# Second-half adaLN modulation (gt1, sh2, sc2, gt2) moved from TensorE accumulation to VectorE partial sums with a ones-matmul reduction, spread over both retention loops

A Trainium2 kernel in Tile, reviewed for correctness before it was run.

## The reference

~~~python
import jax, jax.numpy as jnp
from jax import lax
import numpy as np
D_MODEL = 1024
BATCH = 1
SEQ = 2048
DEPTH = 1
DEC_BATCH = 1
DEC_SEQ = 256
PAST_LEN = 128
MIX_WIDTH = D_MODEL
FNET_WIDTH = D_MODEL // 2
FNET_GROUPS = 4
FNET_GROUP_DIM = FNET_WIDTH // FNET_GROUPS
RET_WIDTH = MIX_WIDTH - FNET_WIDTH
RET_HEADS = 4
RET_HEAD_DIM = RET_WIDTH // RET_HEADS
D_FF = 4 * D_MODEL
CHUNK = 128
ROPE_BASE = 10000.0
EPS = 1e-6
N_MOD = 6
IN_WIDTH = FNET_WIDTH + 4 * RET_WIDTH
SPLITS = (FNET_WIDTH, FNET_WIDTH + RET_WIDTH, FNET_WIDTH + 2 * RET_WIDTH, FNET_WIDTH + 3 * RET_WIDTH)
DECAY_OFFSET_FWD = 0.0
DECAY_OFFSET_BWD = 0.5
kernel_name = "hymba_fnet_retnet_adaln_encoder"
def rmsnorm(x, g):
    xf = x.astype(jnp.float32)
    y = xf * lax.rsqrt(jnp.mean(xf * xf, axis=-1, keepdims=True) + EPS)
    return (y * g.astype(jnp.float32)).astype(x.dtype)
def modulate(h, shift, scale):
    return h * (1.0 + scale[:, None, :]) + shift[:, None, :]
def rotary(x):
    S = x.shape[1]
    half = x.shape[-1] // 2
    inv = ROPE_BASE ** (-jnp.arange(half, dtype=jnp.float32) / half)
    ang = jnp.arange(S, dtype=jnp.float32)[:, None] * inv[None, :]
    cos = jnp.cos(ang)[None, :, None, :]
    sin = jnp.sin(ang)[None, :, None, :]
    xf = x.astype(jnp.float32)
    x1, x2 = xf[..., :half], xf[..., half:]
    return jnp.concatenate([x1 * cos - x2 * sin, x1 * sin + x2 * cos], axis=-1)
def log_gammas(offset):
    return jnp.log1p(-jnp.exp2(-5.0 - offset - jnp.arange(RET_HEADS, dtype=jnp.float32)))
def retention_chunkwise(q, k, v, log_g, strict):
    B, S, H, Dh = q.shape
    N = S // CHUNK
    qc = q.reshape(B, N, CHUNK, H, Dh)
    kc = k.reshape(B, N, CHUNK, H, Dh)
    vc = v.reshape(B, N, CHUNK, H, Dh)
    pos = jnp.arange(CHUNK, dtype=jnp.float32)
    diff = pos[:, None] - pos[None, :]
    mask = (diff > 0) if strict else (diff >= 0)
    decay = jnp.where(mask[None], jnp.exp(log_g[:, None, None] * jnp.maximum(diff, 0.0)[None]), 0.0)
    scores = jnp.einsum('bnihd,bnjhd->bnhij', qc, kc) * decay[None, None]
    inner = jnp.einsum('bnhij,bnjhe->bnihe', scores, vc)
    zeta = jnp.exp(log_g[:, None] * (CHUNK - 1.0 - pos)[None])
    kv = jnp.einsum('bnjhd,hj,bnjhe->bnhde', kc, zeta, vc)
    chunk_decay = jnp.exp(log_g * CHUNK)[None, :, None, None]
    def step(state, kv_n):
        return state * chunk_decay + kv_n, state
    _, prev = lax.scan(step, jnp.zeros((B, H, Dh, Dh), q.dtype), jnp.moveaxis(kv, 1, 0))
    prev = jnp.moveaxis(prev, 0, 1)
    xi = jnp.exp(log_g[:, None] * (pos + 1.0)[None])
    cross = jnp.einsum('bnihd,hi,bnhde->bnihe', qc, xi, prev)
    return (inner + cross).reshape(B, S, H, Dh)
def hybrid_mixer(h, w_in, w_fnet, w_out):
    B, S, _ = h.shape
    proj = h @ w_in
    u, q, k, v, g = jnp.split(proj, SPLITS, axis=-1)
    ug = u.reshape(B, S, FNET_GROUPS, FNET_GROUP_DIM).astype(jnp.float32)
    f = jnp.fft.fft2(ug, axes=(1, 3), norm='ortho').real
    f = jnp.einsum('bsgc,gcd->bsgd', f.astype(h.dtype), w_fnet).reshape(B, S, FNET_WIDTH)
    q = rotary(q.reshape(B, S, RET_HEADS, RET_HEAD_DIM))
    k = rotary(k.reshape(B, S, RET_HEADS, RET_HEAD_DIM)) * (RET_HEAD_DIM ** -0.5)
    v = v.reshape(B, S, RET_HEADS, RET_HEAD_DIM).astype(jnp.float32)
    fwd = retention_chunkwise(q, k, v, log_gammas(DECAY_OFFSET_FWD), False)
    bwd = jnp.flip(retention_chunkwise(jnp.flip(q, 1), jnp.flip(k, 1), jnp.flip(v, 1),
                                       log_gammas(DECAY_OFFSET_BWD), True), axis=1)
    r = fwd + bwd
    r = r * lax.rsqrt(jnp.mean(r * r, axis=-1, keepdims=True) + EPS)
    r = r.reshape(B, S, RET_WIDTH).astype(h.dtype) * jax.nn.silu(g)
    return jnp.concatenate([f, r], axis=-1) @ w_out
def encoder_layer(x, c, ada_w, ada_b, norm_mix, w_in, w_fnet, w_out, norm_mlp, w_mlp_in, w_mlp_out):
    mod = jax.nn.silu(c) @ ada_w + ada_b
    sh1, sc1, gt1, sh2, sc2, gt2 = jnp.split(mod, N_MOD, axis=-1)
    h = modulate(rmsnorm(x, norm_mix), sh1, sc1)
    x = x + gt1[:, None, :] * hybrid_mixer(h, w_in, w_fnet, w_out)
    h = modulate(rmsnorm(x, norm_mlp), sh2, sc2)
    x = x + gt2[:, None, :] * (jnp.square(jax.nn.relu(h @ w_mlp_in)) @ w_mlp_out)
    return x
def run_trunk(x, c, ada_w, ada_b, norm_mix, w_in, w_fnet, w_out, norm_mlp, w_mlp_in, w_mlp_out, norm_final):
    for l in range(DEPTH):
        x = encoder_layer(x, c, ada_w[l], ada_b[l], norm_mix[l], w_in[l], w_fnet[l], w_out[l],
                          norm_mlp[l], w_mlp_in[l], w_mlp_out[l])
    return rmsnorm(x, norm_final)
def setup_inputs(seed: int = 0) -> dict:
    key = jax.random.key(seed)
    ks = jax.random.split(key, 16)
    f32 = jnp.float32
    nrm = lambda k, shape, s: jax.random.normal(k, shape, f32) * s
    return {
        "x_prompt": nrm(ks[0], (BATCH, SEQ, D_MODEL), 1.0),
        "x_sample": nrm(ks[1], (DEC_BATCH, DEC_SEQ, D_MODEL), 1.0),
        "c_prompt": nrm(ks[2], (BATCH, D_MODEL), 1.0),
        "c_sample": nrm(ks[3], (DEC_BATCH, D_MODEL), 1.0),
        "ada_w": nrm(ks[4], (DEPTH, D_MODEL, N_MOD * D_MODEL), 0.5 * D_MODEL ** -0.5),
        "ada_b": nrm(ks[5], (DEPTH, N_MOD * D_MODEL), 0.02),
        "norm_mix": 1.0 + nrm(ks[6], (DEPTH, D_MODEL), 0.02),
        "w_in": nrm(ks[7], (DEPTH, D_MODEL, IN_WIDTH), D_MODEL ** -0.5),
        "w_fnet": nrm(ks[8], (DEPTH, FNET_GROUPS, FNET_GROUP_DIM, FNET_GROUP_DIM), FNET_GROUP_DIM ** -0.5),
        "w_out": nrm(ks[9], (DEPTH, MIX_WIDTH, D_MODEL), MIX_WIDTH ** -0.5),
        "norm_mlp": 1.0 + nrm(ks[10], (DEPTH, D_MODEL), 0.02),
        "w_mlp_in": nrm(ks[11], (DEPTH, D_MODEL, D_FF), D_MODEL ** -0.5),
        "w_mlp_out": nrm(ks[12], (DEPTH, D_FF, D_MODEL), D_FF ** -0.5),
        "norm_final": 1.0 + nrm(ks[13], (D_MODEL,), 0.02),
    }
def reference(x_prompt, x_sample, c_prompt, c_sample, ada_w, ada_b, norm_mix, w_in, w_fnet, w_out,
              norm_mlp, w_mlp_in, w_mlp_out, norm_final):
    y_prompt = run_trunk(x_prompt, c_prompt, ada_w, ada_b, norm_mix, w_in, w_fnet, w_out,
                         norm_mlp, w_mlp_in, w_mlp_out, norm_final)
    y_sample = run_trunk(x_sample, c_sample, ada_w, ada_b, norm_mix, w_in, w_fnet, w_out,
                         norm_mlp, w_mlp_in, w_mlp_out, norm_final)
    return (y_prompt, y_sample)
_drawn_inputs = setup_inputs
def setup_inputs(seed=0):
    import zlib
    import numpy as np
    out = dict(_drawn_inputs(seed))
    spreads = {}
    factors = {'norm_mix': 8.0, 'norm_mlp': 6.355, 'norm_final': 2.75}
    for name, (base, spread) in spreads.items():
        noise = np.random.default_rng([zlib.crc32(name.encode()), seed]).standard_normal(out[name].shape)
        drawn = base * np.exp(spread * noise) if base else spread * noise
        out[name] = __import__('jax').numpy.asarray(drawn.astype(out[name].dtype))
    for name, factor in factors.items():
        out[name] = (out[name] * factor).astype(out[name].dtype)
    return out
~~~

## The kernel before

This version passed the check below.

Parts that the change does not touch are left out, as marked.

~~~python
import math
from contextlib import ExitStack
import numpy as np
import concourse.bass as bass
import concourse.tile as tile
from concourse import mybir
from concourse._compat import with_exitstack
F32 = mybir.dt.float32
F32R = mybir.dt.float32r
AF = mybir.ActivationFunctionType
ALU = mybir.AluOpType
P = 128
D = 1024
KD = 8
FF = 4096
NP = 16
NS = 2
NT = NP + NS
H = 4
EPS = 1e-6
SLOTS = {"V": 8, "F": 12, "W0": 8, "W1": 8, "S": 13, "G": 4, "H": 4, "PA": 3, "PB": 3, "PC": 2}
STEPS = (("A11", "B11", "X"), ("A12", "B21", "Y"), ("S2", "T2", "X"), ("S1", "T1", "Z"),
         ("S3", "T3", "X"), ("S4", "B22", "Z"), ("A22", "T4", "X"))
@with_exitstack
def encoder(ctx: ExitStack, tc: tile.TileContext, a):
    nc = tc.nc
    act, dve, pool, pe, sp = nc.scalar, nc.vector, nc.gpsimd, nc.tensor, nc.sync
    cp = ctx.enter_context(tc.tile_pool(name="cp", bufs=1))
    sm = ctx.enter_context(tc.tile_pool(name="sm", bufs=4))
    def open_pools(side, names):
        return {n: tc.alloc_tile_pool(name=n, bufs=1, side=side, reuse_waits="tile") for n in names}
    def open_psum(names):
        return {n: tc.alloc_tile_pool(name="ps" + n, bufs=1, space=bass.MemoryType.PSUM, reuse_waits="tile")
# ... lines 34 to 38 left out
    pad = tc.alloc_tile_pool(name="pad", bufs=1, side="right")
    pad.tile([P, 24], F32, name="pad")
    sl = open_pools("left", "VF")
    sr = open_pools("right", ("W1", "H", "G", "W0", "S"))
    ps = open_psum(("PC", "PB", "PA"))
    pools = {**sl, **sr}
    def nm(s):
        counter[0] += 1
        return f"{s}{counter[0]}"
    def t4(name, tag, dt=F32):
        return pools[tag].tile([P, 1024], dt, tag=tag, name=nm(name), bufs=SLOTS[tag])
    def t2(name, tag="G"):
        return pools[tag].tile([P, 512], F32, tag=tag, name=nm(name), bufs=SLOTS[tag])
    def tps(name, tag="PB"):
        return ps[tag].tile([P, 512], F32, tag=tag, name=nm(name), bufs=SLOTS[tag])
    def tsm(shape, name="sm", dt=F32):
        return sm.tile(shape, dt, tag=name, name=nm(name))
    def dram(shape, name):
        return tc.dram_tile(shape, F32, name=nm(name))
    def split(src, hi, lo):
        act.copy(hi, src)
        dve.tensor_tensor(out=lo, in0=src, in1=hi.bitcast(F32), op=ALU.subtract)
    def mm(out, l, r, first, last):
        pe.matmul(out, l, r, start=first, stop=last)
    def three(f, ks, by_k=False):
        ks = list(ks)
        todo = [(p_, k) for k in ks for p_ in range(3)] if by_k else [(p_, k) for p_ in range(3) for k in ks]
        for n, (p_, k) in enumerate(todo):
            f(p_, k, n == 0, n == len(todo) - 1)
    ident = cp.tile([P, P], F32, name="ident")
    zc = cp.tile([P, 8], F32, name="zc")
    mhalf = cp.tile([P, 4], F32, name="mhalf")
    dve.memset(mhalf, -0.5)
    aff = cp.tile([P, 4, 2, KD], F32, name="aff")
    def rstd_from(ss, n, scale):
        v = tsm([P, 4], "rv")
        pool.tensor_scalar(out=v[:, :n], in0=ss[:, :n], scalar1=scale, scalar2=EPS,
                           op0=ALU.mult, op1=ALU.add)
        r = tsm([P, 4], "rr")
        pool.tensor_tensor(out=r[:, :n], in0=v[:, :n], in1=mhalf[:, :n], op=ALU.pow)
        return r
    ada_view = a["ada_w"][0].rearrange("(k p) n -> p k n", p=P)
    def ada_load(bt, k, tag):
        out = []
        for hf in range(2):
            t = t4("ada", tag)
            c0 = bt * 2048 + hf * 1024
            sp.dma_start(out=t, in_=ada_view[:, k, c0:c0 + 1024])
            out.append(t)
        return out
    w_in_v = a["w_in"][0].rearrange("(k p) n -> p k n", p=P)
    def load_w_in(c0, tag, w=None, kks=range(4), rtag="S"):
        hi, lo = w or ([], [])
        for kk in kks:
            raw = t4("raw", rtag)
            sp.dma_start(out=raw.rearrange("p (k n) -> p k n", k=2),
                         in_=w_in_v[:, 2 * kk:2 * kk + 2, c0:c0 + 512])
            h = t4("whi", tag, F32R)
            l = t4("wlo", tag, F32R)
            split(raw, h, l)
            hi += [h[:, 0:512], h[:, 512:1024]]
            lo += [l[:, 0:512], l[:, 512:1024]]
        return hi, lo
    def seq(t):
        return 0 if t < NP else 1
    def xrows(n, t):
        if t < NP:
            return a[n + "_prompt"][0, t * P:(t + 1) * P, :]
        return a[n + "_sample"][0, (t - NP) * P:(t - NP + 1) * P, :]
    def norm_scale(x, junk):
        ss = tsm([P, 4], "ss")
        act.activation(junk, x, AF.Square, accum_out=ss[:, 0:1])
        return rstd_from(ss, 1, 1.0 / D)
    def affine_T(xs, ia, s, h, tag="PB"):
        for half in range(2):
            tp = tps("tp", tag)
            for i in range(4):
                k = 4 * half + i
                pe.transpose(tp[:, i * P:(i + 1) * P], xs[:, k * P:(k + 1) * P], ident)
            for i in range(4):
                k = 4 * half + i
                o, p_ = h[:, k * P:(k + 1) * P], tp[:, i * P:(i + 1) * P]
                sc, bi = aff[:, ia, s, k:k + 1], aff[:, ia + 1, s, k:k + 1]
                if i == 3:
                    dve.tensor_scalar(out=o, in0=p_, scalar1=sc, scalar2=bi, op0=ALU.mult, op1=ALU.add)
                else:
                    act.activation(o, p_, AF.Identity, scale=sc, bias=bi)
    hd = {}
    xt = {}
# ... lines 128 to 131 left out
    def prep_a(t):
        x = xt[t]
        hh_[t] = t4("hhi", "S", F32R)
        r = norm_scale(x, hh_[t])
        dve.tensor_scalar(out=x, in0=x, scalar1=r[:, 0:1], scalar2=None, op0=ALU.mult)
    def tp_half(t, half):
        tp = tps("tp")
        for i in range(4):
            k = 4 * half + i
            pe.transpose(tp[:, i * P:(i + 1) * P], xt[t][:, k * P:(k + 1) * P], ident)
        return tp
    def prep_half(t, half, tp, on_act, lo):
        h, hi = xt[t], hh_[t]
        for i in range(4):
            k = 4 * half + i
            o, p_ = h[:, k * P:(k + 1) * P], tp[:, i * P:(i + 1) * P]
            sc, bi = aff[:, 0, seq(t), k:k + 1], aff[:, 1, seq(t), k:k + 1]
            if on_act:
                act.activation(o, p_, AF.Identity, scale=sc, bias=bi)
            else:
                dve.tensor_scalar(out=o, in0=p_, scalar1=sc, scalar2=bi, op0=ALU.mult, op1=ALU.add)
        c = slice(half * 512, half * 512 + 512)
        split(h[:, c], hi[:, c], lo[:, c])
    def proj_half(o, hl, w, half):
        hi, lo = hl
        whi, wlo = w
        three(lambda p_, k, first, last: mm(o, (hi, hi, lo)[p_][:, k * P:(k + 1) * P], (whi, wlo, whi)[p_][k],
                                            first and half == 0, last and half == 1),
              range(4 * half, 4 * half + 4))
    def prep_b(t):
        h = xt.pop(t)
        hi = hh_.pop(t)
        affine_T(h, 0, seq(t), h)
        hd[t] = dram([P, D], "hd")
# ... lines 166 to 169 left out
    def proj(hl, w):
        o = tps("proj", "PA")
        hi, lo = hl
        whi, wlo = w
        three(lambda p_, k, first, last: mm(o, (hi, hi, lo)[p_][:, k * P:(k + 1) * P], (whi, wlo, whi)[p_][k],
                                            first, last), range(KD))
        return o
    def heads(x):
        return x.rearrange("p (h d) -> p h d", h=H)
    def rotary(src, t, out):
        rp = sm.tile([P, 256], F32, tag="rope", name=nm("rope"), bufs=2)
        tt = t if t < NP else t - NP
        sp.dma_start(out=rp, in_=a["c_rope"][tt * P:(tt + 1) * P, :])
        tmp = t2("rt", "H")
        cosb = rp[:, 0:P].unsqueeze(1).to_broadcast([P, H, P])
        sinb = rp[:, P:2 * P].rearrange("p (c d) -> p c d", c=2).unsqueeze(1).to_broadcast([P, H, 2, 64])
        sw = src.rearrange("p (h c d) -> p h c d", h=H, c=2)[:, :, ::-1, :]
        dve.tensor_tensor(out=tmp.rearrange("p (h c d) -> p h c d", h=H, c=2), in0=sw, in1=sinb, op=ALU.mult)
        dve.tensor_tensor(out=heads(out), in0=heads(src), in1=cosb, op=ALU.mult)
        dve.tensor_tensor(out=out, in0=out, in1=tmp, op=ALU.add)
    def add(o, x, y):
# ... lines 191 to 193 left out
    def sadd(o, x, c, y, op=ALU.add):
        dve.scalar_tensor_tensor(out=o, in0=x, scalar=c, in1=y, op0=ALU.mult, op1=op)
    def pair(name):
        t = t4(name, "F")
# ... lines 198 to 249 left out
        ):
            z, w = zpair(d)
            sadd(z, gx, cx, x)
            sadd(w, gy, cy, y, op)
        z, w = zpair(4)
        sub(z, ss_[0][0], ss_[2][0])
        sub(w, ss_[1][0], ss_[3][0])
        p_, q_ = pair("pq")
        sub(p_, ss_[1][1], ss_[3][1])
        add(q_, ss_[1][1], ss_[3][1])
        for d, c, op in ((2, C2, ALU.add), (6, -C2, ALU.subtract)):
            z, w = zpair(d)
            sadd(z, p_, c, ss_[0][1])
            sadd(w, q_, C2, ss_[2][1], op)
    order = [17, 16]
    for b in range(7, -1, -1):
        order += [b + 8, b]
    LEAD = order[:3]
    load_x(LEAD[0])
    sp.dma_start(out=ident, in_=a["c_id"])
    boot = t4("boot", "F")
    rows = boot[0:32, 896:1024]
    for i, n in enumerate(("c_prompt", "c_sample", "norm_mix", "norm_mlp")):
        sp.dma_start(out=rows[8 * i:8 * i + 8, :], in_=a[n].rearrange("o (r c) -> (o r) c", c=P))
    brow = boot[0:12, 0:512]
    sp.dma_start(out=brow, in_=a["ada_b"].rearrange("o (r c) -> (o r) c", c=512))
    load_x(LEAD[1])
    load_x(LEAD[2])
    rT = tps("rT", "PC")
    pe.transpose(rT[:, :32], rows, ident[:32, :32])
    cT = boot[:, 512:768].rearrange("p (k s) -> p k s", k=KD)
    dve.memset(cT, 0.0)
    act.activation(cT[:, :, 0:2], rT[:, 0:16].rearrange("p (s k) -> p k s", s=2), AF.Silu)
    gT = cp.tile([P, 2, KD], F32, name="gT")
    dve.tensor_copy(gT, rT[:, 16:32].rearrange("p (s k) -> p s k", s=2))
    gates = dram([2, 2, D], "gates")
    def ada_begin(bt):
        m = tps("ada", "PC")
        for j in range(4):
            r = bt * 4 + j
            mm(m[32 * j:32 * j + 32, :], ident[0:12, r:r + 1].to_broadcast([12, 32]), brow, True, False)
        return m
    def ada_step(m, k, tiles):
        for j in range(4):
            mm(m[32 * j:32 * j + 32, :], cT[:, k, :],
               tiles[j // 2][:, (j % 2) * 512:(j % 2) * 512 + 512], False, k == KD - 1)
    def ada_end(bt, m):
        s = t2("adas", "H")
        act.copy(s, m)
        tr = tps("adat", "PC")
        for i in range(4):
            pe.transpose(tr[:, i * P:(i + 1) * P], s[:, i * P:(i + 1) * P], ident)
        v = tr.rearrange("p (m j s) -> p s j m", m=4, j=4)
        def shift(dst, j0):
            for s_ in range(2):
                dve.tensor_copy(dst[:, s_, :].rearrange("p (j m) -> p j m", j=2), v[:, s_, j0:j0 + 2, :])
        def scale(dst, j0, g):
            for s_ in range(2):
                dve.scalar_tensor_tensor(out=dst[:, s_, :].rearrange("p (j m) -> p j m", j=2),
                                         in0=v[:, s_, j0:j0 + 2, :], scalar=1.0,
                                         in1=g.rearrange("p (j m) -> p j m", j=2),
                                         op0=ALU.add, op1=ALU.mult)
        def gate(i, j0):
            for j in range(2):
                sp.dma_start(out=gates[i, :, j * 512:(j + 1) * 512],
                             in_=s[32 * (j0 + j):32 * (j0 + j) + 2, :])
        if bt == 1:
            gate(0, 0)
            shift(aff[:, 3], 2)
        else:
            scale(aff[:, 2], 0, gT[:, 1, :])
            gate(1, 2)
    gF = [1.0 - 2.0 ** (-5.0 - h) for h in range(H)]
    gB = [1.0 - 2.0 ** (-5.5 - h) for h in range(H)]
    def ada0(c, h, m):
        for kp in range(2):
            for j in range(2):
                g = 2 * kp + j
                if kp == 0:
                    mm(m[32 * g:32 * g + 32, :],
                       ident[0:12, 2 * j + c:2 * j + c + 1].to_broadcast([12, 32]), brow, True, False)
        for k2 in range(4):
            ts = []
            for kp in range(2):
                t = t4("ada", "F")
                sp.dma_start(out=t.rearrange("p (j n) -> p j n", j=2),
                             in_=ada_view[:, 2 * k2 + kp, 0:2048].rearrange("p (j c n) -> p j c n", j=2, c=2)[:, :, c, :])
                ts.append(t)
            for kp in range(2):
                for j in range(2):
                    g = 2 * kp + j
                    mm(m[32 * g:32 * g + 32, :], cT[:, 2 * k2 + kp, :], ts[kp][:, j * 512:j * 512 + 512],
                       kp == 1 and k2 == 0, k2 == 3)
    def ada0_end(c, m):
        s = t2("adas", "H")
        act.copy(s, m)
        tr = tps("adat", "PC")
        for i in range(4):
            pe.transpose(tr[:, i * P:(i + 1) * P], s[:, i * P:(i + 1) * P], ident)
        v = tr.rearrange("p (m g s) -> p g s m", m=4, g=4)
        od = tsm([P, 16], "od")
        odv = od.rearrange("p (g s m) -> p g s m", g=2, s=2)
        dve.tensor_copy(odv, v[:, 2:4, 0:2, :])
        ks = slice(4 * c, 4 * c + 4)
        dve.tensor_tensor(out=odv, in0=v[:, 0:2, 0:2, :], in1=odv, op=ALU.add)
        dve.scalar_tensor_tensor(out=aff[:, 0, :, ks], in0=odv[:, 1], scalar=1.0,
                                 in1=gT[:, 0, ks].unsqueeze(1).to_broadcast([P, 2, 4]),
                                 op0=ALU.add, op1=ALU.mult)
        dve.tensor_copy(aff[:, 1, :, ks], odv[:, 0])
    for t in LEAD:
        prep_a(t)
    w_u = ([], [])
    lead_o, lead_lo = {}, {}
    for c in range(2):
        tph = [tp_half(t, c) for t in LEAD]
        m0 = tps("ada", "PC")
        ada0(c, 0, m0)
        load_w_in(0, "V", w_u, range(2 * c, 2 * c + 2), "F")
# ... lines 368 to 386 left out
    for n, t in enumerate(order):
# ... lines 388 to 392 left out
        if 4 <= n + 1 < NT:
            nxt = prep_b(order[n + 1])
        pu = lead_o[t] if n < 3 else proj(hl, w_u)
        if t >= NP:
            if t == 17:
                us = pair("us")
            act.copy(us[t - 16], pu)
            if t == 16:
# ... lines 401 to 404 left out
                sp.dma_start(out=zsd, in_=zs)
        else:
            if t >= 8:
                up[t - 8] = pair("u")
# ... lines 409 to 417 left out
    for d in list(range(1, 8)) + [0]:
        zd[d] = dram([P, 1024], "zd")
        sp.dma_start(out=zd[d], in_=zfull[d])
    mixd = {t: dram([P, KD, P], "mixd") for t in range(NT)}
    fn = {}
    def fnet_begin():
        ccs = sm.tile([P, 256], F32, tag="rope", name=nm("ccs"), bufs=2)
        sp.dma_start(out=ccs, in_=a["c_cs"])
        wf = t2("wf", "H")
        sp.dma_start(out=wf.rearrange("p (g d) -> p g d", g=4), in_=a["w_fnet"][0].rearrange("g c d -> c g d"))
        fn["mh"], fn["ml"], fn["mf"] = t4("mh", "F", F32R), t4("ml", "F", F32R), t4("mf", "F")
        for i in range(2):
            pm = tps("pm")
            for g in range(4):
                gs = slice(g * P, (g + 1) * P)
                mm(pm[:, gs], ccs[:, i * P:(i + 1) * P], wf[:, gs], True, True)
            c = slice(i * 512, (i + 1) * 512)
            split(pm, fn["mh"][:, c], fn["ml"][:, c])
            act.copy(fn["mf"][:, c], pm)
    def mst(n, i, g):
        return fn[n][:, i * 512 + g * P:i * 512 + (g + 1) * P]
    def dft(src, c0, nz, tab, nt, alts):
        n = 512 * nz
        z = t4("z", "F")[:, :n]
        sp.dma_start(out=z, in_=src[:, c0:c0 + n])
        zh = t4("zh", "F", F32R)[:, :n]
        zl = t4("zl", "F", F32R)[:, :n]
        split(z, zh, zl)
        outs = []
        for gp in range(2):
            o = tps("dft")
            for gi in range(2):
# ... lines 450 to 456 left out
                for i, (l, r) in enumerate(terms):
                    mm(o[:, gi * 256:(gi + 1) * 256], l, r, i == 0, i == len(terms) - 1)
            outs.append(o)
        return outs
    def tab_load(src, n):
# ... lines 462 to 472 left out
    def mix3(o, gp, gi, i, y, first, last):
        g = 2 * gp + gi
        yh = yv(y[gp][0])[:, gi, i].rearrange("p d x -> p (d x)")
        yl = yv(y[gp][1])[:, gi, i].rearrange("p d x -> p (d x)")
        mm(o, mst("mh", i, g), yh, first, False)
        mm(o, mst("mh", i, g), yl, False, False)
        mm(o, mst("ml", i, g), yh, False, last)
    def fnet_sample():
        y = new_y()
# ... lines 482 to 484 left out
        for gp in range(2):
            o = tps("fs")
            for gi in range(2):
                oo = o[:, gi * 256:(gi + 1) * 256]
                mix3(oo, gp, gi, 0, y, True, False)
                mix3(oo, gp, gi, 1, y, False, True)
            f = t2("fs", "H")
            act.copy(f.rearrange("p (g c d) -> p g d c", g=2, d=2), o.rearrange("p (g d c) -> p g d c", g=2, d=2))
            for i in range(2):
                sp.dma_start(out=mixd[16 + i][:, 2 * gp:2 * gp + 2, :],
                             in_=f.rearrange("p (g s) -> p g s", g=2)[:, :, i * P:(i + 1) * P])
    def f_out(gp, A, B, d0, nd):
        Av = A.rearrange("p (g d c) -> p g d c", g=2, d=nd)
        Bv = B.rearrange("p (g d c) -> p g d c", g=2, d=nd)
        for q in range(4):
# ... lines 500 to 502 left out
            if d0 < 8:
                lo_d = 1 if d0 == 0 else 0
                cr = slice(96 - 32 * q, 128 - 32 * q)
                first = 16 - (d0 + lo_d)
# ... lines 507 to 510 left out
    def fnet_dft(d):
        if d == 0:
            fn["fq"] = [[t4("fq", "V") for _ in range(4)] for _ in range(2)]
        if d % 2 == 0 and d < 8:
            fn["y"] = new_y()
        tb = tab_load(a["c_t"][d], 768)
        if d in (0, 8):
            outs = dft(zd[0], 512 * (d // 8), 1, tb, 384, [128])
        else:
            outs = dft(zd[d], 0, 2, tb, 384, [128, 0])
        if d == 8:
# ... lines 522 to 524 left out
            fn["y"] = y8
        else:
            split_y(outs, fn["y"], d % 2)
    def fnet_mix(d0):
        nd = 1 if d0 == 8 else 2
        y = fn["y"]
        for gp in range(2):
            pa = tps("pa")
            pb = tps("pb")
            for i, o in ((0, pa), (1, pb)):
                for gi in range(2):
                    if nd == 2:
                        mix3(o[:, gi * 256:(gi + 1) * 256], gp, gi, i, y, True, True)
                    else:
                        c = gp * 512 + gi * 256 + i * P
                        mm(o[:, gi * P:(gi + 1) * P], mst("mf", i, 2 * gp + gi), y[:, c:c + P], True, True)
            A = t2("fa", "H")
            act.copy(A[:, :nd * 256], pa[:, :nd * 256])
            f_out(gp, A[:, :nd * 256], pb[:, :nd * 256], d0, nd)
    def fnet_store():
        for gp in range(2):
            for q in range(4):
                for i in range(4):
                    sp.dma_start(out=mixd[4 * q + i][:, 2 * gp:2 * gp + 2, :],
                                 in_=fn["fq"][gp][q].rearrange("p (g s) -> p g s", g=2)[:, :, i * P:(i + 1) * P])
    jobs = [[fnet_begin], [fnet_sample]]
    for d in range(9):
        j = [lambda d=d: fnet_dft(d)]
        if d % 2 or d == 8:
            j.append(lambda d=d: fnet_mix(d - d % 2))
        if d == 8:
            j.append(fnet_store)
        jobs.append(j)
    hraw = {}
    def fetch_h(t):
        hraw[t] = t4("h", "S")
        sp.dma_start(out=hraw[t], in_=hd[t])
    def load_h(t):
        h = hraw.pop(t)
        hi = t4("hhi", "S", F32R)
        lo = t4("hlo", "S", F32R)
        split(h, hi, lo)
        return hi, lo
    kvd, sbd = {}, {}
    sb_state = None
    ada_jobs = []
    for bt in (1, 2):
        ada_jobs += [(bt, k) for k in range(KD)]
    ada_m = {}
    order = [17, 16] + list(range(NP - 1, -1, -1))
    fetch_h(order[0])
    fetch_h(order[1])
    nxt = load_h(order[0])
    w_q = w_g = None
    def state_b(t, kv, vz, prev):
        pkv = tps("kvb", "PC")
        for h in range(H):
            hs = slice(h * P, (h + 1) * P)
            mm(pkv[:, hs], kv[:, hs], vz[:, hs], True, True)
        new = t2("sbn")
        if prev is None:
            dve.tensor_copy(new, pkv)
        else:
            for h in range(H):
                hs = slice(h * P, (h + 1) * P)
                sadd(new[:, hs], prev[:, hs], gB[h] ** 128, pkv[:, hs])
        sbd[t - 1] = dram([P, 512], "sbd")
        sp.dma_start(out=sbd[t - 1], in_=new)
        return new
    pend = None
    for n, t in enumerate(order):
        hl = nxt
        if n + 2 < NT:
            fetch_h(order[n + 2])
        if n + 1 < NT:
            nxt = load_h(order[n + 1])
        if pend is not None:
            sb_state = state_b(*pend, None if pend[0] in (17, 15) else sb_state)
            pend = None
        if n >= 1 and jobs:
            for f in jobs.pop(0):
                f()
        if n >= 1 and ada_jobs:
            bt, k = ada_jobs.pop(0)
            if k == 0:
                ada_m[bt] = ada_begin(bt)
            ada_step(ada_m[bt], k, ada_load(bt, k, "S"))
            if k == KD - 1:
                ada_end(bt, ada_m[bt])
        kv = t4("kv", "S")
        pv = proj(hl, w_v)
        act.copy(kv[:, 512:1024], pv)
        pk = proj(hl, w_k)
        rotary(pk, t, kv[:, 0:512])
        kvd[t] = dram([P, 1024], "kvd")
        sp.dma_start(out=kvd[t], in_=kv)
        if t not in (0, 16):
            vz = t2("vz")
            pool.tensor_tensor(out=heads(vz), in0=heads(kv[:, 512:1024]),
                               in1=zc[:, 4:8].unsqueeze(2).to_broadcast([P, H, P]), op=ALU.mult)
            pend = (t, kv, vz)
        if n == 12:
            w_q = load_w_in(512, "V")
        if n == 14:
            w_g = load_w_in(2048, "F")
    dec = t2("dec", "H")
    sp.dma_start(out=dec, in_=a["c_dec"])
    xi = t4("xi", "F")
    sp.dma_start(out=xi, in_=a["c_xi"])
    w_out_v = a["w_out"][0].rearrange("(k p) n -> p k n", p=P)
    wo_hi, wo_lo = [[], []], [[], []]
    def load_w_out(i):
        half, kk = divmod(i, 4)
        raw = t4("raw", "S")
        sp.dma_start(out=raw.rearrange("p (k n) -> p k n", k=2),
                     in_=w_out_v[:, 2 * kk:2 * kk + 2, half * 512:half * 512 + 512])
        hh = t4("wohi", f"W{half}", F32R)
        ll = t4("wolo", f"W{half}", F32R)
        split(raw, hh, ll)
        wo_hi[half] += [hh[:, 0:512], hh[:, 512:1024]]
        wo_lo[half] += [ll[:, 0:512], ll[:, 512:1024]]
    def transpose4(src):
        o = tps("tr", "PB")
        for h in range(H):
            hs = slice(h * P, (h + 1) * P)
            pe.transpose(o[:, hs], src[:, hs], ident)
        return o
    def retention(t, kv, s_b, q, sg, s_f):
# ... lines 653 to 660 left out
        if not first:
            dve.tensor_tensor(out=qx[:, 0:512], in0=tq, in1=xi[:, 0:512], op=ALU.mult)
        if not last:
            dve.tensor_tensor(out=qx[:, 512:1024], in0=tq, in1=xi[:, 512:1024], op=ALU.mult)
        psc = tps("sc", "PC")
        for h in range(H):
            hs = slice(h * P, (h + 1) * P)
            mm(psc[:, hs], qk[:, 512 + h * P:512 + (h + 1) * P], qk[:, hs], True, True)
        sT = qk[:, 0:512]
        dve.tensor_tensor(out=sT, in0=psc, in1=dec, op=ALU.mult)
        po = tps("o", "PC")
        for h in range(H):
# ... lines 673 to 675 left out
            if not first:
                terms.append((qx[:, hs], s_f[:, hs]))
            if not last:
                terms.append((qx[:, vs], s_b[:, hs]))
            terms.append((sT[:, hs], kv[:, vs]))
            for i, (l, r) in enumerate(terms):
                mm(po[:, hs], l, r, i == 0, i == len(terms) - 1)
        new = None
        if not last:
            vz = t2("vz")
            pool.tensor_tensor(out=heads(vz), in0=heads(kv[:, 512:1024]),
                               in1=zc[:, 0:4].unsqueeze(2).to_broadcast([P, H, P]), op=ALU.mult)
            pkv = tps("kvf", "PB")
            for h in range(H):
                hs = slice(h * P, (h + 1) * P)
                mm(pkv[:, hs], kv[:, hs], vz[:, hs], True, True)
            new = t2("sfn")
            if first:
                dve.tensor_copy(new, pkv)
            else:
                for h in range(H):
                    hs = slice(h * P, (h + 1) * P)
# ... lines 698 to 700 left out
    def ret_norm(t, sg):
        r = sg[:, 512:1024]
        rt = t2("rT")
        ss = tsm([P, 4], "ss")
        for h in range(H):
# ... lines 706 to 708 left out
        for h in range(H):
            hs = slice(h * P, (h + 1) * P)
            dve.scalar_tensor_tensor(out=r[:, hs], in0=r[:, hs], scalar=rs[:, h:h + 1],
                                     in1=sg[:, hs], op0=ALU.mult, op1=ALU.mult)
        tr = transpose4(r)
        act.copy(rt, tr)
        sp.dma_start(out=mixd[t][:, 4:8, :], in_=rt.rearrange("p (k s) -> p k s", k=4))
    def load_mix(t):
# ... lines 717 to 726 left out
        mix_[t] = load_mix(t)
    order2 = list(range(NT))
    fetch_h(0)
    fetch_h(1)
    nxt = load_h(0)
    s_f = None
    pend = pendR = None
    for n, t in enumerate(order2):
        hl = nxt
        kv = t4("kv", "S")
        sp.dma_start(out=kv, in_=kvd[t])
        if n + 2 < NT:
            fetch_h(order2[n + 2])
        if n + 1 < NT:
            nxt = load_h(order2[n + 1])
        if pendR is not None:
            ret_norm(*pendR)
            pendR = None
        if pend is not None:
            s_f = retention(*pend, s_f)
            pendR = (pend[0], pend[4])
        pq = proj(hl, w_q)
        qs = t4("q", "F")
        q, s_b = qs[:, 0:512], qs[:, 512:1024]
        qr = t2("qr", "H")
        act.copy(qr, pq)
        rotary(qr, t, q)
        if t not in (15, 17):
            sp.dma_start(out=s_b, in_=sbd[t])
        pg = proj(hl, w_g)
        sg = t4("sg", "F")
        act.activation(sg[:, 0:512], pg, AF.Silu)
        pend = (t, kv, s_b, q, sg)
        if 5 <= n < 13:
            load_w_out(n - 5)
        if n == NT - 2:
            fetch_d(0)
        if n == NT - 1:
            fetch_d(1)
    ret_norm(*pendR)
    retention(*pend, s_f)
    ret_norm(pend[0], pend[4])
    close(sl)
    NC, NPC = 3, 3
    CW = NPC * P
    NG, GJ = 4, 4
    hp = tc.alloc_tile_pool(name="hp", bufs=1, side="left", reuse_waits="tile")
    x1d, h2d = {}, {}
    def load_gate(i, s, make):
        g = make("gate")
        sp.dma_start(out=g, in_=gates[i, s:s + 1, :].to_broadcast([P, D]))
        return g
    def mlp_norm(t, x1):
        xs = t4("xs", "S")
        r = norm_scale(x1, xs)
        dve.tensor_scalar(out=xs, in0=x1, scalar1=r[:, 0:1], scalar2=None, op0=ALU.mult)
        return xs
    def left_ops():
        return {n: [hp.tile([P, 4, CW], F32R, tag="op", name=nm("op" + n), bufs=14) for _ in range(2)]
                for n, _, _ in STEPS}
    def form_left(ops, pr, ha, hb, make):
        lo, hi = slice(0, 512), slice(512, 1024)
        s1, s2, s3, s4 = (make("s") for _ in range(4))
        add(s1, hb[:, lo], hb[:, hi])
        sub(s2, s1, ha[:, lo])
        sub(s3, ha[:, lo], hb[:, lo])
        sub(s4, ha[:, hi], s2)
# ... lines 794 to 798 left out
    h_even = None
    gate = None
    pend1, pend2 = [], []
    units = [[t] for t in range(NP)] + [[NP, NP + 1]]
    for n in range(len(units) + 2):
        if 2 <= n + 1 <= NP:
            fetch_d(n + 1)
        for t, h, xs in pend2:
            affine_T(xs, 2, seq(t), h, "PC" if t >= NP else "PB")
            if t >= 2 * NPC:
                h2d[t] = dram([P, D], "h2d")
                sp.dma_start(out=h2d[t], in_=h)
            elif t % 2 == 0:
                h_even = h
            else:
                form_left(left, t // 2, h_even, h, t2)
        pend2 = [(*p_, mlp_norm(*p_)) for p_ in pend1]
        pend1 = []
        if n < len(units):
            ts = units[n]
            if ts[0] in (0, NP):
                gate = load_gate(0, seq(ts[0]), lambda s: t4(s, "S"))
            for half in range(2):
                hs = slice(half * 512, half * 512 + 512)
                for t in ts:
# ... lines 824 to 826 left out
                    wh, wl = wo_hi[half], wo_lo[half]
                    three(lambda p_, k, first, last: mm(o, (hi, hi, lo)[p_][:, k * P:(k + 1) * P],
                                                        (wh, wl, wh)[p_][k], first, last), range(KD), t == NT - 1)
                    g_ = t2("go", "H")
                    dve.tensor_tensor(out=g_, in0=o, in1=gate[:, hs], op=ALU.mult)
                    dve.tensor_tensor(out=x1[:, hs], in0=x1[:, hs], in1=g_, op=ALU.add)
            for t in ts:
                mix_.pop(t)
                x1d[t] = dram([P, D], "x1d")
                sp.dma_start(out=x1d[t], in_=x_[t])
                pend1.append((t, x_.pop(t)))
            if n == NP - 1:
                fetch_d(NP + 1)
    close(sr)
    close(ps)
    BANKS = {"Z": 2, "Y": 2, "X": 4}
    ps = open_psum(BANKS)
    def add_mm(i, out, l, r, first, last):
        fresh = i in (0, 1, 3)
        pe.matmul(out, l, r, start=first and fresh, stop=last, skip_group_check=not fresh)
    def bank(b):
        return ps[b].tile([P, 512], F32, tag=b, name=nm("m" + b), bufs=BANKS[b])
    wp = open_pools("right", ("wop1", "wop2", "wop3", "wop4", "wop5", "wop0", "raw", "gap", "mid", "hid", "hs", "s"))
    wp["gap"].tile([P, 128], F32, name="gap")
    def wt(tag, s, shape, bufs, dt=F32):
        return wp[tag].tile(shape, dt, tag=tag, name=nm(s), bufs=bufs)
    w_mi = a["w_mlp_in"][0].rearrange("(k p) n -> p k n", p=P)
    w_mo = a["w_mlp_out"][0].rearrange("(f p) n -> p f n", p=P)
    NB = [4] * (NG - 1) + [7]
# ... lines 856 to 859 left out
    def load_mi(q):
        b = {}
        for n, k0, c0 in (("B11", 0, 0), ("B21", 4, 0), ("B12", 0, 2048), ("B22", 4, 2048)):
            b[n] = raw_w("mr")
            sp.dma_start(out=b[n].rearrange("p (k n) -> p k n", k=4),
                         in_=w_mi[:, k0:k0 + 4, c0 + 256 * q:c0 + 256 * q + 256])
        out = {}
        def op(n):
            out[n] = [wt(f"wop{nop[0] % 6}", "w" + n, [P, 1024], 2, F32R) for _ in range(2)]
            nop[0] += 1
            split(b[n], *out[n])
        b["T1"], b["T2"], b["T4"] = raw_w("t1"), raw_w("t2"), b["B21"]
        op("B11")
        op("B21")
# ... lines 874 to 888 left out
    for c in range(NC):
        if c:
            left = left_ops()
            for pr in range(NPC):
                hab = []
                for i in range(2):
                    h = raw_w("hr")
                    sp.dma_start(out=h, in_=h2d[2 * (NPC * c + pr) + i])
                    hab.append(h)
                form_left(left, pr, *hab, lambda s: wt("s", s, [P, 512], 4))
        for q in range(8):
# ... lines 900 to 902 left out
            for i, (ln, rn, bn) in enumerate(STEPS):
                for f in range(2):
# ... lines 905 to 912 left out
                    if i in (0, 2, 3):
                        kept[i] = mid("c")
                        act.copy(kept[i], o[:, :CW])
                    hf = hid[f]
                    if i == 1:
                        dve.tensor_tensor(out=hf[:, :, 0, :], in0=cols(o), in1=cols(kept[0]), op=ALU.add)
                    elif i == 4:
                        dve.tensor_tensor(out=hf[:, :, 2, :], in0=cols(o), in1=cols(kept[3]), op=ALU.add)
                    elif i == 5:
                        dve.tensor_tensor(out=hf[:, :, 1, :], in0=cols(o), in1=cols(kept[2]), op=ALU.add)
                        act.activation(hf[:, :, 0:3, :], hf[:, :, 0:3, :], AF.Relu)
                    elif i == 6:
                        act.activation(hf[:, :, 3, :], cols(o), AF.Relu)
                        flat = hf.rearrange("p a b s -> p (a b s)")
                        act.activation(flat, flat, AF.Square)
                        j = 2 * q + f
                        dst = hidd[c][j // GJ][:, j % GJ].rearrange("a p n -> p a n")
                        if j // GJ == NG - 1:
                            x = wt("hs", "hs", [P, NPC, 3, P], 2)
                            s2, s3, s4 = (x[:, :, m] for m in range(3))
                            sub(s3, hf[:, :, 0], hf[:, :, 3])
                            add(hf[:, :, 3], hf[:, :, 3], hf[:, :, 2])
                        sp.dma_start(out=dst[:, :, 0:4 * P], in_=hf.rearrange("p a b s -> p a (b s)"))
# ... lines 936 to 941 left out
    HB = GJ * 7 * P
    VB = {"woA": (1024, 23), "woB": (1024, 9), "ho": (1024, 6), "raw": (1024, 5), "acc": (2048, 2),
          "hr1": (HB, 1), "hr0": (HB, 1)}
    vp = open_pools("left", VB)
    def v1(s, tag, dt=F32):
        n, bufs = VB[tag]
        return vp[tag].tile([P, n], dt, tag=tag, name=nm(s), bufs=bufs)
# ... lines 949 to 973 left out
    ADDR = (0, 0, 1, 3, 3, 1, 2)
# ... lines 975 to 1050 left out
_INS = ["x_prompt", "x_sample", "c_prompt", "c_sample", "ada_w", "ada_b", "norm_mix", "w_in", "w_fnet",
        "w_out", "norm_mlp", "w_mlp_in", "w_mlp_out", "norm_final"]
_OUTS = {"y_prompt": (1, 2048, 1024), "y_sample": (1, 256, 1024)}
# ... lines 1054 to 1098 left out
def kernel(**inputs):
# ... lines 1100 to 1105 left out
    for n, v in arrays.items():
        ap[n] = nc.dram_tensor(n, v.shape, mybir.dt.from_np(v.dtype), kind="ExternalInput").ap()
    for n, s in _OUTS.items():
        ap[n] = nc.dram_tensor(n, s, F32, kind="ExternalOutput").ap()
# ... lines 1110 to 1114 left out
~~~

## The change

The four modulation vectors that are not needed until after the mixer are now built in 1024-column pieces. For each 128-row block of `ada_w`, VectorE multiplies by the per-partition SiLU condition and adds into two SBUF accumulators, one per sequence. When a piece is complete, a matmul against a tile of ones sums over partitions and adds the bias row. This frees TensorE and a long-held PSUM bank, and spreads the weight loads over the backward-state loop and the forward retention loop.

~~~diff
--- before.py
+++ after.py
@@ -68,8 +68,11 @@
     ident = cp.tile([P, P], F32, name="ident")
     zc = cp.tile([P, 8], F32, name="zc")
     mhalf = cp.tile([P, 4], F32, name="mhalf")
     dve.memset(mhalf, -0.5)
+    ones = cp.tile([P, 32], F32, name="ones")
+    dve.memset(ones, 1.0)
+    c2 = cp.tile([P, KD, 4], F32, name="c2")
     aff = cp.tile([P, 4, 2, KD], F32, name="aff")
     def rstd_from(ss, n, scale):
         v = tsm([P, 4], "rv")
         pool.tensor_scalar(out=v[:, :n], in0=ss[:, :n], scalar1=scale, scalar2=EPS,
@@ -77,16 +80,8 @@
         r = tsm([P, 4], "rr")
         pool.tensor_tensor(out=r[:, :n], in0=v[:, :n], in1=mhalf[:, :n], op=ALU.pow)
         return r
     ada_view = a["ada_w"][0].rearrange("(k p) n -> p k n", p=P)
-    def ada_load(bt, k, tag):
-        out = []
-        for hf in range(2):
-            t = t4("ada", tag)
-            c0 = bt * 2048 + hf * 1024
-            sp.dma_start(out=t, in_=ada_view[:, k, c0:c0 + 1024])
-            out.append(t)
-        return out
     w_in_v = a["w_in"][0].rearrange("(k p) n -> p k n", p=P)
     def load_w_in(c0, tag, w=None, kks=range(4), rtag="S"):
         hi, lo = w or ([], [])
         for kk in kks:
@@ -279,47 +274,55 @@
     pe.transpose(rT[:, :32], rows, ident[:32, :32])
     cT = boot[:, 512:768].rearrange("p (k s) -> p k s", k=KD)
     dve.memset(cT, 0.0)
     act.activation(cT[:, :, 0:2], rT[:, 0:16].rearrange("p (s k) -> p k s", s=2), AF.Silu)
+    dve.tensor_copy(c2[:, :, 0:2], cT[:, :, 0:2])
     gT = cp.tile([P, 2, KD], F32, name="gT")
     dve.tensor_copy(gT, rT[:, 16:32].rearrange("p (s k) -> p s k", s=2))
     gates = dram([2, 2, D], "gates")
-    def ada_begin(bt):
+    acc_ = [None, None]
+    def ada_piece(pc, k):
+        w = t4("ada", "S")
+        c0 = 2048 + pc * 1024
+        sp.dma_start(out=w, in_=ada_view[:, k, c0:c0 + 1024])
+        for s_ in range(2):
+            if k == 0:
+                acc_[s_] = t4("adacc", "S")
+                dve.tensor_scalar(out=acc_[s_], in0=w, scalar1=c2[:, k, s_:s_ + 1], scalar2=None, op0=ALU.mult)
+            else:
+                dve.scalar_tensor_tensor(out=acc_[s_], in0=w, scalar=c2[:, k, s_:s_ + 1], in1=acc_[s_],
+                                         op0=ALU.mult, op1=ALU.add)
+        if k == KD - 1:
+            ada_end(pc)
+    def ada_end(pc):
+        br = t2("br", "H")
+        sp.dma_start(out=br[0:12, :], in_=a["ada_b"].rearrange("o (r c) -> (o r) c", c=512))
         m = tps("ada", "PC")
-        for j in range(4):
-            r = bt * 4 + j
-            mm(m[32 * j:32 * j + 32, :], ident[0:12, r:r + 1].to_broadcast([12, 32]), brow, True, False)
-        return m
-    def ada_step(m, k, tiles):
-        for j in range(4):
-            mm(m[32 * j:32 * j + 32, :], cT[:, k, :],
-               tiles[j // 2][:, (j % 2) * 512:(j % 2) * 512 + 512], False, k == KD - 1)
-    def ada_end(bt, m):
+        for g in range(4):
+            s_, hf = divmod(g, 2)
+            r = 4 + 2 * pc + hf
+            o = m[32 * g:32 * g + 32, :]
+            mm(o, ident[0:12, r:r + 1].to_broadcast([12, 32]), br[0:12, :], True, False)
+            mm(o, ones, acc_[s_][:, hf * 512:hf * 512 + 512], False, True)
         s = t2("adas", "H")
         act.copy(s, m)
+        if pc in (0, 3):
+            for g in range(4):
+                s_, hf = divmod(g, 2)
+                sp.dma_start(out=gates[pc // 3, s_:s_ + 1, hf * 512:hf * 512 + 512], in_=s[32 * g:32 * g + 1, :])
+            return
         tr = tps("adat", "PC")
         for i in range(4):
             pe.transpose(tr[:, i * P:(i + 1) * P], s[:, i * P:(i + 1) * P], ident)
-        v = tr.rearrange("p (m j s) -> p s j m", m=4, j=4)
-        def shift(dst, j0):
-            for s_ in range(2):
-                dve.tensor_copy(dst[:, s_, :].rearrange("p (j m) -> p j m", j=2), v[:, s_, j0:j0 + 2, :])
-        def scale(dst, j0, g):
-            for s_ in range(2):
-                dve.scalar_tensor_tensor(out=dst[:, s_, :].rearrange("p (j m) -> p j m", j=2),
-                                         in0=v[:, s_, j0:j0 + 2, :], scalar=1.0,
-                                         in1=g.rearrange("p (j m) -> p j m", j=2),
+        v = tr.rearrange("p (m g r) -> p g r m", m=4, g=4)
+        for s_ in range(2):
+            x = v[:, 2 * s_:2 * s_ + 2, 0, :]
+            if pc == 1:
+                dve.tensor_copy(aff[:, 3, s_, :].rearrange("p (j m) -> p j m", j=2), x)
+            else:
+                dve.scalar_tensor_tensor(out=aff[:, 2, s_, :].rearrange("p (j m) -> p j m", j=2), in0=x, scalar=1.0,
+                                         in1=gT[:, 1, :].rearrange("p (j m) -> p j m", j=2),
                                          op0=ALU.add, op1=ALU.mult)
-        def gate(i, j0):
-            for j in range(2):
-                sp.dma_start(out=gates[i, :, j * 512:(j + 1) * 512],
-                             in_=s[32 * (j0 + j):32 * (j0 + j) + 2, :])
-        if bt == 1:
-            gate(0, 0)
-            shift(aff[:, 3], 2)
-        else:
-            scale(aff[:, 2], 0, gT[:, 1, :])
-            gate(1, 2)
     gF = [1.0 - 2.0 ** (-5.0 - h) for h in range(H)]
     gB = [1.0 - 2.0 ** (-5.5 - h) for h in range(H)]
     def ada0(c, h, m):
         for kp in range(2):
@@ -566,12 +569,9 @@
         split(h, hi, lo)
         return hi, lo
     kvd, sbd = {}, {}
     sb_state = None
-    ada_jobs = []
-    for bt in (1, 2):
-        ada_jobs += [(bt, k) for k in range(KD)]
-    ada_m = {}
+    ada_jobs = [(pc, k) for pc in range(4) for k in range(KD)]
     order = [17, 16] + list(range(NP - 1, -1, -1))
     fetch_h(order[0])
     fetch_h(order[1])
     nxt = load_h(order[0])
@@ -603,15 +603,10 @@
             pend = None
         if n >= 1 and jobs:
             for f in jobs.pop(0):
                 f()
-        if n >= 1 and ada_jobs:
-            bt, k = ada_jobs.pop(0)
-            if k == 0:
-                ada_m[bt] = ada_begin(bt)
-            ada_step(ada_m[bt], k, ada_load(bt, k, "S"))
-            if k == KD - 1:
-                ada_end(bt, ada_m[bt])
+        if n >= 1:
+            ada_piece(*ada_jobs.pop(0))
         kv = t4("kv", "S")
         pv = proj(hl, w_v)
         act.copy(kv[:, 512:1024], pv)
         pk = proj(hl, w_k)
@@ -756,8 +751,10 @@
         pg = proj(hl, w_g)
         sg = t4("sg", "F")
         act.activation(sg[:, 0:512], pg, AF.Silu)
         pend = (t, kv, s_b, q, sg)
+        if ada_jobs:
+            ada_piece(*ada_jobs.pop(0))
         if 5 <= n < 13:
             load_w_out(n - 5)
         if n == NT - 2:
             fetch_d(0)
~~~

## The check

The check is the build for the chip, then a run in the instruction-level simulator with its race detector on. The run must end, and the outputs must be finite and agree with the reference within bounds. The ways it can end:

A. it passes
B. a data race: two accesses to the same memory (SBUF, PSUM or DRAM) that nothing orders, a PSUM bank conflict among them
C. a semaphore race: a wait that different increments can meet, or an increment or clear that is not ordered with a wait and can change what the wait sees
D. deadlock or hang: instructions wait on each other for ever, whether the build finds the cycle, the simulator stops, or the run times out
E. NaN or inf turns up in an output or on the way
F. wrong values: finite, but they differ from the reference by more than the check allows
G. a read of memory that was never written or still holds another tile's data, or an access out of bounds
H. the build refuses the kernel: no space, an operand or instruction that the hardware rules do not allow, or a check of the builder such as low-precision accumulation
I. the chip stops the program with an error

## The review, before the run

**Job count.** `ada_jobs` holds 4 × 8 = 32 entries. The first loop pops one at n = 1..17, which is 17, with no guard needed. The second loop pops under `if ada_jobs:` at n = 0..14, which is the remaining 15. Piece 0 ends at n = 8 and piece 1 at n = 16 of the first loop. Piece 2 ends at n = 6 and piece 3 at n = 14 of the second. `load_gate(0, ...)` and `affine_T(xs, 2, ...)` come after both loops, so each of these consumers follows its producer.

**Columns and bias.** `c0 = 2048 + pc * 1024` gives gt1, sh2, sc2, gt2 for pc = 0..3. The bias row `4 + 2 * pc + hf` runs from 4 to 11, which matches `ada_b` cut into 12 rows of 512. `gates[pc // 3]` gives 0 for gt1 and 1 for gt2.

**Arithmetic.** `c2[:, k, s_]` is SiLU(c) at row k·128+p, the same row as `ada_view[:, k]`. At k = 0 `tensor_scalar` overwrites the accumulator, so nothing stale is read. Later trips update it in place with identical input and output addresses. Only columns 0:2 of `c2` are written, and only those are read. Everything stays fp32.

**PSUM.** Each 32-partition quadrant of `m` gets a K=12 bias matmul with start, then the ones matmul without start. The Trainium skill's "PSUM — Partial Sum Buffer" page says start clears the bits per bank and quadrant, so the four groups do not disturb each other. All 128 × 512 elements are written before `act.copy(s, m)`. The old code held `m` in PC across eight trips; the new one takes and returns it inside `ada_end`. With two PC slots, `m` and then `tr` fit.

**Layout after the transpose.** `tr[p, 128m + 32g + r]` holds `s[32g + r, 128m + p]`. `v[:, 2*s_:2*s_+2, 0, :]` is [P, 2, 4] with k = 4·hf + m, matching the `(j m)` view of `aff`. The gate stores take row 32g, and all 32 rows of a group are equal.

**S slots (13).** The accumulators now hold two slots for eight trips.
- First loop, entering the jobs: two operand pairs (4), one raw h, two accumulators, so 7. One `ada` tile or `kv` makes 8. The tags of `new_y` and `tab_load` are not visible. Four y tiles plus two table tiles in S would make exactly 13.
- Second loop, in retention: two pairs (4), raw h, two `kv`, two accumulators, so 9. `qk` and `qx`, if both are in S, make 11.
- Accumulators are released by n = 14, before `fetch_d(0)` at n = 16.

No cycle appears unless the hidden jobs hold seven or more S tiles.

**H slots (4).** `dec`, `br` and `s` make three in the second loop. The rotary temporaries of that trip are finished in program order.

**Ordering.** `w`, the accumulators, `br`, `s` and `gates` are all tracked tiles, so read, write and reuse waits are generated. `c2` is written after the SiLU and no longer needs `boot` later. The ada0 path still uses `brow` and `cT` while `boot` is live.

**Operand rules.** Pointer scalars are [P, 1] fp32. The two-input VectorE ops start at partition 0. The 32-column outputs at partitions 0, 32, 64 and 96 repeat a form the old kernel used.

**Space, the least trusted place.** `ones` and `c2` add 256 bytes per partition to `cp`. `hp` (84 KiB) plus the right pools (132 KiB) make 216 KiB, and the final left pools also sum to 216 KiB. The visible `cp` and `sm` tiles add about 3.5 KiB and `pad` adds 96 bytes. That leaves over 4 KiB below 224 KiB if little is reserved for descriptors. The reservation and some of the MLP pool sizes are not visible. `pad` was not changed, so slot alignment between left and right pools moves, which costs waits, not correctness.

Chances: A 0.70, B 0.02, C 0.01, D 0.06, E 0.01, F 0.04, G 0.02, H 0.13, I 0.01.

Forecast: A

## The result

The version passed the check. It also gave the right result on a Trainium2 chip.

## Which parts matter

Each of these was run through the same check:

- the change without its part at lines 81 to 88 (from `def ada_load(bt, k, tag):`) of the kernel before: passed the check

## Why

**Trip counts.** `ada_jobs` has 32 entries. The first loop has `NT` = 18 trips and pops one for n = 1..17, so 17 go. The second pops under `if ada_jobs:` at n = 0..14, so the other 15 go.
- Piece 0 closes at n = 8 and piece 1 at n = 16 of the first loop.
- Piece 2 starts at n = 17 there and closes at n = 6 of the second loop; piece 3 closes at n = 14.
- - The visible readers, `load_gate(0, ...)` and `affine_T(xs, 2, ...)`, come after both loops in code.

Had the second pop been left out, pieces 2 and 3 would never close. `aff[:, 2]` and `gates[1]` would then be read unwritten (not run).

**Accumulators.** At k = 0 `tensor_scalar` overwrites `acc_[s_]`. For k = 1..7 the in-place `scalar_tensor_tensor` adds on VectorE. Tile sees each of these accesses and orders them. The pair is rebound at each piece's k = 0, after the earlier pair's last reader, the ones matmul in `ada_end`.

**Partition sum in PSUM.** Group g writes `m[32 * g:32 * g + 32, :]`, one whole quadrant. The bias matmul carries `start`, and the ones matmul does not. The page "PSUM — Partial Sum Buffer" of the Trainium skill says that the start of a group clears written-bits for the bank in the quadrants it writes only, so the four groups stay apart. With `start` True on the ones matmul as well, the bias would have been lost on the chip (not run).

**Layout.** All 32 rows of a group are equal, so row 32g is enough, both for the gate store and for index 0 of `r` in `"p (m g r) -> p g r m"`. With g = 2·s + hf, the slice `2 * s_:2 * s_ + 2` gives the two halves of one sequence, in the (j m) order of `aff`. Swapping `s_` and `hf` in the matmul loop alone would have mixed sequences with halves (not run).

**Slots.** The new work keeps two S tiles for eight trips at a time and needs one `ada` tile per trip, where the old step used two. The visible second-loop tiles that stay in S across steps come to nine of 13 with the accumulators; the trip's `ada` tile and, at n = 5..12, the `raw` tile of `load_w_out` make eleven, without what the hidden lines may take. PC no longer gives up one of its two slots across trips, since `m` is taken inside `ada_end`.

The bias row is loaded again into `br`, and SiLU(c) is kept in `c2`, so later pieces need nothing from `boot`. That matters for F. The second loop holds eight `w_g` tiles and `xi`, and `sg` of the last trip with `q` and `sg` of this one makes 12 of 12 on the visible lines. Reading `brow` there would have kept `boot` in F as well. Whether that would deadlock or only cost waits was not run.

**Space.** `ones` and `c2` add 128 bytes each per partition. The pools around `hp` keep the sizes that the kernel before was built with.

**What the runs settle.** The full version passed. Leaving out the change's part at `ada_load` also passed; that part only removes a helper which nothing calls any more. It tells nothing about the accumulators, the ones matmul or the layout. The S count of the hidden jobs rests on the pass alone.

## On a chip

The result shown includes a right answer on a Trainium2 chip, so the simulator pass leaves no question of correctness open for that run. Nothing shown gives timings, so whether moving the sums from TensorE to VectorE pays is open.

## The review in hindsight

The forecast was right. The deciding steps were the job count (17 pops, then 15, with pieces closing at n = 8, 16, 6 and 14) and the quadrant argument for the bias and ones matmuls. With the transpose index `32g + r` and the column and bias offsets, they answer the wrong-values and unwritten-read cases for the visible lines of the change.

One place was left more open than it had to be. The review gave space the least trust, with "if little is reserved for descriptors" and 0.13 for H. The visible pools around `hp` already add up to 216 KiB in the kernel before, which passed, so a 16 KiB reservation was ruled out by the printed code and its result. Only the added 256 bytes remained to be doubted.

The review also covered the F slots too thinly. It noted that `c2` "no longer needs `boot` later" but did not count F, which by the visible lines is full at 12 in the second loop. That count is what makes the separate `br` load worth checking.

## What to carry to other kernels

When work is spread from one loop over two, count the pops of each loop and the trip at which each piece closes, then place every reader after the last close. When an accumulator moves from PSUM to SBUF, recount the slots of its new tag with the accumulator held for all its trips, and check which old tiles the later steps would still keep alive. When partitions are summed by a matmul with ones, check that groups open at once in a bank, each with its own start, own separate 32-partition quadrants and that only the first matmul of a group carries start.
